# A change to a kernel

A Trainium2 kernel in Tile. Each change is traced through the code before it is run; then its result is given, and at the end why.

## The inputs

From the reference program:

~~~python
D_MODEL = 1024
BATCH = 1
SEQ = 4096
DEPTH = 1
CHUNK = 64
D_MIX = D_MODEL
SB_WIDTH = D_MIX // 2
SB_HEADS = 8
SB_HEAD_DIM = SB_WIDTH // SB_HEADS
SB_QBLOCK = 128
ML_WIDTH = D_MIX - SB_WIDTH
ML_HEADS = 4
ML_HEAD_DIM = ML_WIDTH // ML_HEADS
CONV_K = 4
N_IN = 4 * SB_WIDTH + 5 * ML_WIDTH + 2 * ML_HEADS
EPS = 1e-6
GATE_SCALE = 0.1
kernel_name = "hymba_stickbreaking_mlstm_block"
_drawn_inputs = setup_inputs
def setup_inputs(seed: int = 0) -> dict:
    key = jax.random.key(seed)
    ks = jax.random.split(key, 12)
    x = jax.random.normal(ks[0], (BATCH, SEQ, D_MODEL), jnp.float32)
    norm_g = 1.0 + 0.01 * jax.random.normal(ks[1], (DEPTH, D_MODEL), jnp.float32)
    col_scale = jnp.concatenate([jnp.ones((N_IN - 2 * ML_HEADS,), jnp.float32),
                                 jnp.full((2 * ML_HEADS,), GATE_SCALE, jnp.float32)])
    w_in = jax.random.normal(ks[2], (DEPTH, D_MODEL, N_IN), jnp.float32) * (D_MODEL ** -0.5) * col_scale
    b_igate = 0.1 * jax.random.normal(ks[3], (DEPTH, ML_HEADS), jnp.float32)
    b_fgate = (jnp.linspace(3.0, 6.0, ML_HEADS, dtype=jnp.float32)[None, :]
               + 0.01 * jax.random.normal(ks[4], (DEPTH, ML_HEADS), jnp.float32))
    conv_w = jax.random.normal(ks[5], (DEPTH, CONV_K, 2 * ML_WIDTH), jnp.float32) * (CONV_K ** -0.5)
    conv_b = 0.01 * jax.random.normal(ks[6], (DEPTH, 2 * ML_WIDTH), jnp.float32)
    head_norm_g = 1.0 + 0.01 * jax.random.normal(ks[7], (DEPTH, ML_WIDTH), jnp.float32)
    w_out = jax.random.normal(ks[8], (DEPTH, D_MIX, D_MODEL), jnp.float32) * (D_MIX ** -0.5)
    final_norm_g = 1.0 + 0.01 * jax.random.normal(ks[9], (D_MODEL,), jnp.float32)
    return {"x": x, "norm_g": norm_g, "w_in": w_in, "b_igate": b_igate, "b_fgate": b_fgate,
            "conv_w": conv_w, "conv_b": conv_b, "head_norm_g": head_norm_g,
            "w_out": w_out, "final_norm_g": final_norm_g}
def setup_inputs(seed=0):
    import zlib
    import numpy as np
    out = dict(_drawn_inputs(seed))
    spreads = {}
    factors = {'norm_g': 6.009,
     'b_igate': 200.0,
     'conv_b': 27.427,
     'head_norm_g': 200.0,
     'final_norm_g': 185.208}
    for name, (base, spread) in spreads.items():
        noise = np.random.default_rng([zlib.crc32(name.encode()), seed]).standard_normal(out[name].shape)
        drawn = base * np.exp(spread * noise) if base else spread * noise
        out[name] = __import__('jax').numpy.asarray(drawn.astype(out[name].dtype))
    for name, factor in factors.items():
        out[name] = (out[name] * factor).astype(out[name].dtype)
    return out
~~~

## The kernel

This version passes the check below. Parts that the changes do not touch are left out, as marked.

~~~python
from collections import defaultdict
from contextlib import ExitStack
import concourse.bass as bass
import concourse.tile as tile
from concourse import mybir
from concourse._compat import with_exitstack
from concourse.masks import make_identity
F32 = mybir.dt.float32
F32R = mybir.dt.float32r
F16 = mybir.dt.float16
I32 = mybir.dt.int32
AF = mybir.ActivationFunctionType
# ... lines 13 to 29 left out
T_SLOTS = 12
# ... lines 31 to 60 left out
def dense_pass(ctx, tc, x2, norm_g, win_k, wout_k, fn_g, out2, scr_u, scr_m, dram):
    nc = tc.nc
    V, G, A, PE, SP = nc.vector, nc.gpsimd, nc.scalar, nc.tensor, nc.sync
# ... lines 64 to 80 left out
    V.tensor_scalar(out=gk, in0=gp, scalar1=1.0 / SU, scalar2=None, op0=ALU.mult)
# ... lines 82 to 110 left out
    G.iota(kpos, pattern=[[1, 512]], base=0, channel_multiplier=0, allow_small_or_imprecise_dtypes=True)
    qp0 = pl.tile([128, 1], F32, name="d_qp0")
    G.iota(qp0, pattern=[[0, 1]], base=0, channel_multiplier=1, allow_small_or_imprecise_dtypes=True)
# ... lines 114 to 127 left out
    with tc.For_i(0, SB_H // 2, 1) as pair:
        for odd in range(2):
# ... lines 130 to 132 left out
            with tc.For_i(0, NT, 1) as qb:
# ... lines 134 to 137 left out
                for kb in range(NB - 1, -1, -1):
                    PE.matmul(zps, qT, kT[:, kb * 512:(kb + 1) * 512], start=True, stop=True)
                    A.activation(out=bb, in_=zps, func=AF.Sigmoid, scale=-(SB_D ** -0.5))
                    A.activation(out=ss, in_=zps, func=AF.Sigmoid, scale=SB_D ** -0.5)
# ... lines 142 to 179 left out
        G.tensor_scalar(out=s1, in0=s1, scalar1=1.0 / DM, scalar2=EPS, op0=ALU.mult, op1=ALU.add)
        G.tensor_tensor(out=s1, in0=s1, in1=mh, op=ALU.pow)
        V.scalar_tensor_tensor(out=xt, in0=xt, scalar=s1, in1=fg, op0=ALU.mult, op1=ALU.mult)
        SP.dma_start(out=out2[bass.ds(i * 128, 128), :], in_=xt)
@with_exitstack
def main_pass(ctx, tc, x2, norm_g, win, win_k, b_ig, b_fg, conv_w, conv_b, hn_g, wout_k, fn_g,
              out2, scr_u, scr_m, scr_w, scr_M, scr_E, flag):
    nc = tc.nc
    V, G, A, PE, SP = nc.vector, nc.gpsimd, nc.scalar, nc.tensor, nc.sync
    const = ctx.enter_context(tc.tile_pool(name="const", bufs=1))
    wp = ctx.enter_context(tc.tile_pool(name="wp", bufs=1))
# ... lines 191 to 195 left out
    def ps_tile(tag, shape):
        nb = {"pj": 2, "zu": 3, "at": 1, "o": 2}[tag]
        return pp.tile(shape, F32, tag=tag, name="ps_" + tag, bufs=nb)
    PH = {"kl0": (2560, 1), "kl1": (2560, 1), "v": (2112, 5), "z": (2048, 4), "yx": (2048, 1),
          "bP": (2048, 2), "sA": (2048, 4), "ATh": (2048, 2), "ATl": (2048, 2), "O": (2048, 1),
# ... lines 201 to 204 left out
    def at(g, phase=None, fn=None):
        if phase is None:
            g, phase = g
        acts[g, phase].append(fn)
# ... lines 209 to 229 left out
    def split(h, l, src, eng_l=None):
        A.activation(out=h, in_=src, func=AF.Copy)
        (eng_l or V).tensor_tensor(out=l, in0=src, in1=h.bitcast(F32), op=ALU.subtract)
# ... lines 233 to 235 left out
    class Prep:
        def __init__(self, sid, pieces=None):
            self.sid, self.pieces = sid, pieces
        def top(self):
            m = sm.tile([128, 24], F32, tag="wm", name="wm")
            n = 0
            for r, _, _, _ in self.pieces:
                V.tensor_reduce(out=m[:, n:n + r.shape[1]], in_=r, op=ALU.max, axis=AX.X, apply_absolute_value=True)
                n += r.shape[1]
            mk = m[:, 0:n].rearrange("p (a k) -> p a k", k=KT)
            V.tensor_tensor(out=mk, in0=mk, in1=CT[:, 64:72].unsqueeze(1).to_broadcast([128, n // KT, KT]), op=ALU.mult)
            mx = sm.tile([128, 1], F32, tag="wx", name="wx")
            V.tensor_reduce(out=mx, in_=m[:, 0:n], op=ALU.max, axis=AX.X, apply_absolute_value=True)
            self.mb = sm.tile([128, 128], F32, tag="wmb", name="wmb")
            V.tensor_copy(out=self.mb, in_=mx[:, 0:1].to_broadcast([128, 128]))
        def scale(self):
            ps = ps_tile("zu", [128, 128])
            PE.transpose(ps, self.mb, idf)
            mx = sm.tile([128, 1], F32, tag="wx", name="wx")
            V.tensor_reduce(out=mx, in_=ps, op=ALU.max, axis=AX.X)
            V.tensor_scalar(out=mx, in0=mx, scalar1=1e-30, scalar2=1.0 / W_TOP, op0=ALU.max, op1=ALU.mult)
            V.reciprocal(out=SC[:, self.sid, 0:1], in_=mx)
            V.tensor_scalar(out=SC[:, self.sid, 1:2], in0=mx, scalar1=1.0 / SU, scalar2=None, op0=ALU.mult)
            self.gs = sm.tile([128, KT], F32, tag="wgs", name="wgs")
            V.tensor_scalar(out=self.gs, in0=CT[:, 64:72], scalar1=SC[:, self.sid, 0:1], scalar2=None, op0=ALU.mult)
        def split(self, engines):
            for (r, k0, h, l), e in zip(self.pieces, engines):
                self.mult(r, k0, e)
                A.activation(out=h, in_=r, func=AF.Copy)
                e.tensor_tensor(out=l, in0=r, in1=h, op=ALU.subtract)
        def mult(self, r, k0, e):
            kk, c = r.shape[1], r.shape[2]
            e.tensor_tensor(out=r, in0=r, in1=self.gs[:, k0:k0 + kk].unsqueeze(2).to_broadcast([128, kk, c]), op=ALU.mult)
        def mults(self):
            for r, k0, _, _ in self.pieces:
                self.mult(r, k0, G)
        def highs(self, dsts):
            self.pieces = [(r, k0) + tuple(d()) for (r, k0, _, _), d in zip(self.pieces, dsts)]
# ... lines 274 to 288 left out
    def w_raw(box, rawap):
# ... lines 290 to 292 left out
        box.append(r)
    def w_move(sid, c0, when, dsts):
        prep = Prep(sid)
        raws = [[] for _ in dsts]
        steps = (lambda: prep.top(), lambda: prep.scale(), lambda: prep.mults(), lambda: prep.highs(dsts), lambda: prep.lows())
# ... lines 298 to 301 left out
        at((when[0][0], "post"), fn=begin)
        for w, fn in zip(when[1:], steps):
            at(w, fn=fn)
    def w_first(sid, dst, c0, tag, eng_l=G):
        pieces = []
        for j in range(2):
            r = ph_tile(tag, [128, 4, 128])
            SP.dma_start(out=r, in_=win_k[:, 4 * j:4 * j + 4, c0:c0 + 128])
            pieces.append((r, 4 * j, dst[:, 0, 4 * j:4 * j + 4, :], dst[:, 1, 4 * j:4 * j + 4, :]))
# ... lines 311 to 325 left out
        (eng_l or V).tensor_tensor(out=u[:, 1], in0=src, in1=u[:, 0], op=ALU.subtract)
        u_store(p)
    def x_in(p):
        t = us[p] = stage()
        SP.dma_start(out=t, in_=x2[p * 128:(p + 1) * 128, :])
    rnorm = {}
    def u_stats(p):
        t = us[p]
        ss = rnorm[p] = sm.tile([128, 1], F32, tag="ss", name="ss")
        ss2 = sm.tile([128, 2], F32, tag="ss2", name="ss2")
        for half in range(2):
            A.activation(out=ph_tile("yx", [128, 512]), in_=t[:, half * 512:(half + 1) * 512], func=AF.Square, scale=DM ** -0.5 / SU,
                         accum_out=ss2[:, half:half + 1])
        G.tensor_scalar(out=ss, in0=ss2[:, 0:1], scalar1=ss2[:, 1:2], scalar2=EPS / SU ** 2, op0=ALU.add, op1=ALU.add)
        G.tensor_tensor(out=ss, in0=ss, in1=mhalf[:, 0:1], op=ALU.pow)
    def u_scale(p):
        t = us[p]
        V.tensor_scalar(out=t, in0=t, scalar1=rnorm.pop(p), scalar2=None, op0=ALU.mult)
    ggrid = []
    def grid_consts():
        one = ph_tile("yx", [128, 32])
        gs = const.tile([128, 4, 32], F32R, name="gs")
        V.tensor_reduce(out=one, in_=idf.rearrange("p (a j) -> p j a", a=4), op=ALU.add, axis=AX.X)
        for a in range(4):
            V.tensor_copy(out=gs[:, a, :], in_=one)
        ggrid.append(gs)
# ... lines 352 to 358 left out
    def grid_stats(p):
        t = us[p].rearrange("p (k b i) -> p k b i", k=KT, b=4)
        ss4 = sm.tile([128, 4], F32, tag="ss4", name="ss4")
        for b in range(4):
            A.activation(out=ph_tile("yx", [128, KT, 32]), in_=t[:, :, b, :], func=AF.Square, scale=DM ** -0.5 / SU,
                         accum_out=ss4[:, b:b + 1])
        sq = gq4[p] = sm.tile([128, 2, 4], F32R, tag="sq", name="sq")
        G.tensor_copy(out=sq[:, 0, :], in_=ss4)
        G.tensor_tensor(out=sq[:, 1, :], in0=ss4, in1=sq[:, 0, :].bitcast(F32), op=ALU.subtract)
    def grid_sum(p):
        ps = ps_tile("zu", [128, 2, 4])
# ... lines 370 to 372 left out
        V.tensor_reduce(out=r4, in_=ps.rearrange("p e b -> p b e"), op=ALU.add, axis=AX.X)
        G.tensor_scalar(out=r4, in0=r4, scalar1=EPS / SU ** 2, scalar2=None, op0=ALU.add)
        G.tensor_tensor(out=r4, in0=r4, in1=mhalf, op=ALU.pow)
# ... lines 376 to 388 left out
    def u_T(p, half):
        t, u = us[p], u_of(p)
        ks = slice(4 * half, 4 * half + 4)
        ps = ps_tile("zu", [128, 4, 128])
# ... lines 393 to 396 left out
        V.tensor_tensor(out=u[:, 1, ks, :], in0=ps, in1=u[:, 0, ks, :], op=ALU.subtract)
# ... lines 398 to 401 left out
    def t_quantum(g, wt, B, finish):
        run(g, "pre")
        ps = ps_tile("pj", [128, 512])
# ... lines 405 to 412 left out
        run(g, "post")
    def n_mm(ps, p, w, c0, n, first, last, passes=None):
# ... lines 415 to 421 left out
    def sb_nat(sw, Q, i):
        ps = ps_tile("pj", [128, 512])
# ... lines 424 to 441 left out
    def sb_scales(s):
        for pair in range(2):
            q, k = (inv(WTS[s, f"{n}{pair}"]) for n in "qk")
            for j, f in enumerate((1.0, -1.0)):
                V.tensor_scalar(out=SX[:, s, pair, j:j + 1], in0=q, scalar1=f * SB_D ** -0.5 / S_QKV ** 2, scalar2=k,
                                op0=ALU.mult, op1=ALU.mult)
    def sb_zscales(s):
        for pair in range(2):
            V.tensor_scalar(out=SX[:, s, pair, 2:3], in0=inv(WTS[s, f"z{pair}"]), scalar1=1.0 / (S_QKV * S_A),
                            scalar2=inv(WNS[s]), op0=ALU.mult, op1=ALU.mult)
    def sb_carry(pair):
        G.tensor_copy(out=kh[:, 2 * pair:2 * pair + 2, 0:128], in_=kh[:, 2 * pair:2 * pair + 2, 512:640])
        G.tensor_copy(out=kl[pair][:, :, 0:128], in_=kl[pair][:, :, 512:640])
    def fin_z(sid, key, tag):
        def f(ps):
            t = ph_tile(tag, [128, 512])
            A.activation(out=t, in_=ps, func=AF.Sigmoid, scale=inv(sid))
            if key[0] == "sb":
                c = ph_tile("zc", [128, 512])
                A.activation(out=c, in_=ps, func=AF.Copy, scale=SX[:, key[1] // NB, key[2], 2:3])
# ... lines 462 to 466 left out
    def fin_q(pair):
        def f(ps):
            a, b = 2 * pair, 2 * pair + 1
            lo, hi = slice(0, 64), slice(64, 128)
            A.activation(out=qs[lo, a, :], in_=ps[lo], func=AF.Copy, scale=S_QKV)
            A.activation(out=qs[hi, b, :], in_=ps[hi], func=AF.Copy, scale=S_QKV)
# ... lines 473 to 476 left out
    def fin_k(pair):
        def f(ps):
            a, b = 2 * pair, 2 * pair + 1
            lo, hi = slice(0, 64), slice(64, 128)
            for d, e, h in ((lo, lo, a), (hi, hi, b), (hi, lo, a), (lo, hi, b)):
                A.activation(out=kh[d, h, 128:640], in_=ps[e], func=AF.Copy, scale=S_QKV)
# ... lines 483 to 486 left out
    def fin_v(s, p, ps, scale=S_QKV, gate_scale=None):
        t = ph_tile("v", [128, 4, 128], F16)
        src = ps[:, 0:256].rearrange("p (h d) -> p h d", h=4)
        A.activation(out=t[:, :, 0:64], in_=src, func=AF.Copy, scale=scale)
        V.scalar_tensor_tensor(out=t[:, :, 64:128], in0=src, scalar=scale, in1=t[:, :, 0:64],
# ... lines 492 to 495 left out
    def s1(s, B, u):
        head, half = divmod(u, 2)
        pair, odd = divmod(head, 2)
        z = ps_tile("zu", [128, 2, 256])
# ... lines 500 to 503 left out
        b = ph_tile("bP", [128, 2, 256])
        sg = ph_tile("sA", [128, 2, 256])
        A.activation(out=b, in_=z, func=AF.Sigmoid, scale=SX[:, s, pair, 1:2])
        A.activation(out=sg, in_=z, func=AF.Sigmoid, scale=SX[:, s, pair, 0:1])
# ... lines 508 to 515 left out
        V.tensor_tensor_scan(out=bf, data0=bf, data1=D1[:, ::-1], initial=1.0, op0=ALU.mult, op1=ALU.max)
        G.tensor_tensor(out=sg[:, :, 0:255], in0=sg[:, :, 0:255], in1=b[:, :, 1:256], op=ALU.mult)
# ... lines 518 to 521 left out
    def s2(B, u):
# ... lines 523 to 525 left out
        ps = ps_tile("at", [128, 4, 128])
# ... lines 527 to 532 left out
        h = ph_tile("ATh", [128, 4, 128], F16)
        l = ph_tile("ATl", [128, 4, 128], F16)
        A.activation(out=h[:, i:, :], in_=ps[:, i:, :], func=AF.Copy, scale=S_A)
        V.scalar_tensor_tensor(out=l[:, i:, :], in0=ps[:, i:, :], scalar=S_A, in1=h[:, i:, :], op0=ALU.mult, op1=ALU.subtract)
        ust[B, u] = (h, l)
    otile = {}
    def av(s, head, blocks, first=False):
        o = otile[head]
        for (p, q, t, n) in blocks:
            if p < s * NT:
                continue
            q0 = q * 128
            PE.matmul(o[:, q0:q0 + 128 * n], vt[p][:, head, :], t, start=first, stop=False, skip_group_check=True)
# ... lines 546 to 556 left out
    def s3b(s, B, u):
        head, half = divmod(u, 2)
        if half == 0:
            hl = ust.pop((B, u))
            otile[head] = ps_tile("o", [128, 512])
# ... lines 562 to 571 left out
    def s_flush(B):
        sg = lastd.pop("d")
        ps = ps_tile("at", [128, 4, 128])
        PE.transpose(ps[:, 0, :], sg[:, 1, 128:256], idf)
        h = ph_tile("ATh", [128, 4, 128], F16)
        l = ph_tile("ATl", [128, 4, 128], F16)
        A.activation(out=h[:, 0, :], in_=ps[:, 0, :], func=AF.Copy, scale=S_A)
        V.scalar_tensor_tensor(out=l[:, 0, :], in0=ps[:, 0, :], scalar=S_A, in1=h[:, 0, :], op0=ALU.mult, op1=ALU.subtract)
# ... lines 580 to 591 left out
        V.tensor_tensor(out=t[d], in0=o[d], in1=t[d], op=ALU.add)
# ... lines 593 to 600 left out
    def gate_T(b, which):
        ps = ps_tile("zu", [4, 512])
# ... lines 603 to 612 left out
    def gate_e(b):
        A.activation(out=gt["fa"], in_=gt["fa"], func=AF.Exp, scale=-1.0)
# ... lines 615 to 619 left out
        V.tensor_tensor(out=fm, in0=fm, in1=fa, op=ALU.subtract)
# ... lines 621 to 626 left out
        V.tensor_tensor(out=a, in0=ir, in1=bb, op=ALU.subtract)
# ... lines 628 to 639 left out
        V.tensor_tensor(out=v3(R[0:4]), in0=mp[:, 4 * b:4 * b + 4].unsqueeze(2).to_broadcast([4, 4, 128]), in1=v3(M), op=ALU.subtract)
        V.tensor_tensor(out=v3(R[32:36]), in0=v3(a), in1=v3(M)[:, :, 127:128].to_broadcast([4, 4, 128]), op=ALU.subtract)
        V.scalar_tensor_tensor(out=R[64:68], in0=bb, scalar=-1.0, in1=M, op0=ALU.mult, op1=ALU.subtract)
# ... lines 643 to 646 left out
    def gate_cols(b):
        ps = ps_tile("zu", [128, 4, 128])
# ... lines 649 to 651 left out
        V.tensor_copy(out=COLS[:, 4 * b:4 * b + 4, :, :], in_=src[:, :, 1:4, 0:4])
    ys, mD, mE, mK, mC, mH, mvt = {}, {}, {}, {}, {}, {}, {}
    def fin_conv(sid, s, b, hh, isk):
        grp = (4 if isk else 0) + 2 * s + hh
        hl = halo[:, 2 * hh + isk, :]
        def f(ps):
# ... lines 658 to 662 left out
            A.activation(out=raw[:, 3:515], in_=ps, func=AF.Copy, scale=inv(sid))
            A.activation(out=y, in_=raw[:, 3:515], func=AF.Identity, scale=CT[:, 24 + grp:25 + grp], bias=CT[:, 32 + grp:33 + grp])
# ... lines 665 to 670 left out
    def fin_vo(sw, p, ps):
# ... lines 672 to 674 left out
        A.activation(out=t[:, 0:260].rearrange("p (h e) -> p h e", h=2)[:, :, 0:128],
                     in_=ps[:, 0:256].rearrange("p (h e) -> p h e", h=2), func=AF.Copy, scale=inv(WNS[sw]))
        A.activation(out=t[:, 260:516], in_=ps[:, 256:512], func=AF.Sigmoid, scale=inv(WBS[sw]))
# ... lines 678 to 680 left out
    def ml_load(s, b):
        for hh in range(2):
            h = 2 * s + hh
            mD[hh] = ph_tile("bP", [128, 4, 128])
            mE[hh] = ph_tile("sA", [128, 4, 128])
# ... lines 686 to 692 left out
        V.tensor_tensor(out=D, in0=D, in1=col(b, 2, h).to_broadcast([128, 4, 128]), op=ALU.subtract)
        G.affine_select(out=D, in_=D, pattern=[[0, 4], [1, 128]], base=0, channel_multiplier=-1,
                        compare_op=ALU.is_ge, fill=1e30)
    def ml_exp(hh):
        A.activation(out=mD[hh], in_=mD[hh], func=AF.Exp, scale=-1.0)
    def m1(s, b, hh):
        h = 2 * s + hh
        yq, yk = ys[hh, 0], ys[hh, 1]
        sc = ps_tile("zu", [128, 4, 128])
        kt = ps_tile("at", [128, 4, 128])
# ... lines 703 to 706 left out
        V.tensor_tensor(out=mD[hh], in0=sc, in1=mD[hh], op=ALU.mult)
        kw = ph_tile("ATh", [128, 4, 128])
        V.tensor_tensor(out=kw, in0=kt, in1=col(b, 0, h).to_broadcast([128, 4, 128]), op=ALU.mult)
# ... lines 710 to 712 left out
        V.tensor_copy(out=dec[hh], in_=mE[hh][:, :, 127])
        V.tensor_tensor(out=e, in0=e, in1=ys[hh, 0], op=ALU.mult)
    dec = [const.tile([128, 4], F32, name=f"dec{i}") for i in range(2)]
    def m2(s, b, hh, p0):
# ... lines 717 to 722 left out
        for half, tag in ((0, "o"), (1, "zu")):
            ps = ps_tile(tag, [128, 2, 130])
            for j in range(2):
                c = 2 * half + j
                PE.matmul(ps[:, j, :], mK[hh][:, c, :], vaug(p0 + c, hh), start=True, stop=True)
            for j in range(2):
                c = 2 * half + j
                V.scalar_tensor_tensor(out=C[:, c + 1, :], in0=C[:, c, :], scalar=dec[hh][:, c:c + 1], in1=ps[:, j, :],
                                       op0=ALU.mult, op1=ALU.add)
    def m3(s, b, hh, p0):
        h = 2 * s + hh
        H = ph_tile("ATl", [128, 4, 128])
        dn = sm.tile([128, 4], F32, tag="dn", name="dn")
        bs = sm.tile([128, 4, 6], F32, tag="bs", name="bs")
        mv = sm.tile([128, 4, 2], F32, tag="mv", name="mv")
        qe = mE[hh]
        tiles = []
        for half in range(2):
            ps = ps_tile("zu", [128, 2, 130])
            for j in range(2):
                c = 2 * half + j
                PE.matmul(ps[:, j, :], mD[hh][:, c, :], vaug(p0 + c, hh), start=True, stop=False)
                PE.matmul(ps[:, j, :], qe[:, c, :], mC[hh][:, c, :], start=False, stop=True)
            tiles.append(ps)
            A.activation(out=dn[:, 2 * half:2 * half + 2], in_=ps[:, :, 128], func=AF.Abs)
        V.tensor_tensor(out=dn, in0=dn, in1=COLS[:, 4 * b:4 * b + 4, 1, h], op=ALU.max)
        V.reciprocal(out=dn, in_=dn)
        for c in range(4):
            V.scalar_tensor_tensor(out=H[:, c, :], in0=tiles[c // 2][:, c % 2, 0:128], scalar=dn[:, c:c + 1],
                                   in1=mvt[p0 + c][:, 260 + hh * 128:388 + hh * 128], op0=ALU.mult, op1=ALU.mult)
        for c in range(4):
            V.bn_stats(out=bs[:, c, :], in_=H[:, c, :])
            V.bn_aggr(out=mv[:, c, :], in_=bs[:, c, :])
        rs = sm.tile([128, 4], F32, tag="rs", name="rs")
        G.tensor_scalar(out=rs, in0=mv[:, :, 1], scalar1=EPS, scalar2=None, op0=ALU.add)
        G.tensor_tensor(out=rs, in0=rs, in1=mhalf, op=ALU.pow)
        mH[hh] = (H, mv, rs)
    def m3b(hh):
        H, mv, rs = mH[hh]
        for c in range(4):
            V.tensor_scalar(out=H[:, c, :], in0=H[:, c, :], scalar1=mv[:, c, 0:1], scalar2=rs[:, c:c + 1],
                            op0=ALU.subtract, op1=ALU.mult)
    def m4(s, b, hh):
        h = 2 * s + hh
        H = mH[hh][0]
        ps = ps_tile("at", [128, 4, 128])
        for c in range(4):
            PE.transpose(ps[:, c, :], H[:, c, :], idf)
        z = zs.pop(("ml", hh))
        V.scalar_tensor_tensor(out=z, in0=ps.rearrange("p c l -> p (c l)"), scalar=CT[:, 96 + h:97 + h], in1=z,
                               op0=ALU.mult, op1=ALU.mult)
        mix_store(z, b, 4 + h)
    WT, WN, WB = {}, {}, {}
    WTS, WNS, WBS = {}, {}, {}
    def sb_cols(s):
        return {"z0": C_SBZ + 256 * s, "z1": C_SBZ + 256 * s + 128, "q0": C_SBQ + 256 * s, "q1": C_SBQ + 256 * s + 128,
                "k0": C_SBK + 256 * s, "k1": C_SBK + 256 * s + 128}
    def ml_cols(s):
        return {"z0": C_MZ + 256 * s, "z1": C_MZ + 256 * s + 128, "q0": C_MQ + 256 * s, "q1": C_MQ + 256 * s + 128,
                "k0": C_MK + 256 * s, "k1": C_MK + 256 * s + 128}
    ORD = ["z0", "z1", "q0", "k0", "q1", "k1"]
    ORD2 = ["q0", "k0", "q1", "k1", "z0", "z1"]
    def sb_g(B):
        return SB_SLOTS * B
    def ml_g(B):
        return SB_TOTAL + ML_SLOTS * B
    c_g = SB_TOTAL + ML_TOTAL
    def blk_g(Q):
        return sb_g(Q) if Q < 2 * NB else ml_g(Q - 2 * NB)
    for B in range(2 * NB):
        s = B // NB
        for u in range(8):
            g = sb_g(B) + 5 + u
            at(g, "pre", lambda s=s, B=B, u=u: s1(s, B, u))
            at(g, "mid", lambda B=B, u=u: s1b(B, u))
            at(g + 2, "pre", lambda B=B, u=u: s2(B, u))
            at(g + 3, "pre", lambda s=s, B=B, u=u: s3(s, B, u))
            at(g + 3, "mid", lambda s=s, B=B, u=u: s3b(s, B, u))
        nxt = (B + 1) % NB != 0
        for pair in range(2):
            g = sb_g(B) + 8 + 4 * pair
            if nxt:
                at(g, "mid", lambda pair=pair: sb_carry(pair))
# ... lines 806 to 812 stand in the diff
    at(g + 3, "pre", lambda: s_flush2(2 * NB - 1))
    for p in range(4, 128 + 4):
        Q, i = divmod(p, 4)
        gq = blk_g(Q - 1)
        if p < NT:
            if Q == 1:
                at(gq + i, "pre", lambda p=p: x_in(p))
                at(gq + 1 + i, "pre", lambda p=p: (u_stats(p), u_scale(p)))
                gu = gq + i + 3
                at(gu, "pre", lambda p=p: u_T(p, 0))
                at(gu, "mid", lambda p=p: u_T(p, 1))
                at(gu, "post", lambda p=p: u_store(p))
            else:
                at(gq + i - 2, "pre", lambda p=p: x_grid(p))
                at(gq + i, "pre", lambda p=p: grid_stats(p))
                at(gq + i + 1, "mid", lambda p=p: grid_sum(p))
                at(gq + i + 2, "pre", lambda p=p: grid_scale(p))
                gu = gq + i + 2
                at(gu, "mid", lambda p=p: grid_T(p))
                at(gu + 1, "mid", lambda p=p: u_split(p, V if p % 2 else G))
        elif p < 128:
            at(gq + 1 + i, "pre", lambda p=p: u_load(p))
    for b in range(NB):
        g = sb_g(NB + b)
        at(g, "pre", lambda b=b: gate_T(b, 0))
        at(g + 1, "pre", lambda b=b: gate_T(b, 1))
        at(g + 2, "mid", lambda b=b: gate_e(b))
        at(g + 4, "pre", lambda b=b: gate_ln(b))
        at(g + 4, "mid", lambda: G.memset(R, 0.0))
        at(g + 5, "pre", lambda b=b: gate_rows(b))
        at(g + 6, "pre", lambda b=b: gate_max(b))
        at(g + 7, "mid", lambda b=b: gate_args(b))
        at(g + 10, "mid", lambda b=b: gate_exp(b))
        at(g + 11, "pre", lambda b=b: gate_cols(b))
    for B in range(2 * NB):
        s, b = divmod(B, NB)
        g = ml_g(B)
        p0 = 4 * (2 * NB + B)
        at(g + 5, "post", lambda s=s, b=b: ml_load(s, b))
        for hh in range(2):
            at(g + 6 + hh, "post", lambda s=s, b=b, hh=hh: ml_prep(s, b, hh))
            at(g + 7 + hh, "mid", lambda hh=hh: ml_exp(hh))
            at(g + 7 + hh, "mid", lambda hh=hh: m_qe(hh))
            at(g + 8 + hh, "post", lambda s=s, b=b, hh=hh: m1(s, b, hh))
            at(g + 10 + hh, "pre", lambda s=s, b=b, hh=hh, p0=p0: m2(s, b, hh, p0))
            at(g + 11 + hh, "mid", lambda s=s, b=b, hh=hh, p0=p0: m3(s, b, hh, p0))
            at(g + 12 + hh, "mid", lambda hh=hh: m3b(hh))
            at(g + 14 + hh, "pre", lambda s=s, b=b, hh=hh: m4(s, b, hh))
    def dst_T(key):
        def f():
            WT[key] = wt_tile()
            return WT[key][:, 0], WT[key][:, 1]
        return f
    def dst_N(store, sw, tag, i):
        def f():
            if sw not in store:
                store[sw] = wn_tile(tag)
            return [store[sw][:, j, :, 128 * i:128 * i + 128] for j in range(2)]
        return f
    for name in ORD:
        WTS[0, name] = new_sid()
    WNS[0] = new_sid()
    def steps(g, *offs):
        return [(g + o, ph) for o, ph in offs]
    for sw in range(1, 4):
        cols = sb_cols(sw) if sw < 2 else ml_cols(sw - 2)
        sb = sw < 3
        for i, name in enumerate(ORD):
            gi = blk_g(NB * sw - 7 + i)
            WTS[sw, name] = new_sid()
            if sb:
                when = steps(gi, (0, "pre"), (1, "pre"), (2, "mid"), (2, "post"), (6, "pre"), (6, "post"))
            else:
                when = steps(gi, (4, "pre"), (5, "mid"), (6, "mid"), (6, "post"), (8, "pre"), (8, "post"))
            w_move(WTS[sw, name], cols[name], when, [dst_T((sw, name))])
        gi = blk_g(NB * sw - 1)
        nx = gi + (SB_SLOTS if sb else ML_SLOTS)
        c0 = C_SBV + 256 * sw if sw < 2 else C_MV + 256 * (sw - 2)
        WNS[sw] = new_sid()
        w_move(WNS[sw], c0, steps(gi, (-1, "pre"), (1, "pre"), (2, "mid"), (2, "post"), (4, "mid"), (4, "post")),
               [dst_N(WN, sw, "wna", i) for i in range(2)])
        if sw > 1:
# ... lines 895 to 897 left out
            lo = (4, "post") if sw == 2 else (2, "mid")
            w_move(WBS[sw], c0, steps(nx, (-2, "pre"), (-1, "mid"), (0, "mid"), (0, "post"), hi, lo),
# ... lines 900 to 902 left out
    def total_top(src, n, top, out_scale, out_back, back):
        ps = ps_tile("zu", [128, 8])
        PE.matmul(ps[:, 0:n], ones, src, start=True, stop=True)
        mx = sm.tile([128, 1], F32, tag="wx", name="wx")
        V.tensor_reduce(out=mx, in_=ps[:, 0:n], op=ALU.max, axis=AX.X)
        V.tensor_scalar(out=mx, in0=mx, scalar1=1e-30, scalar2=1.0 / top, op0=ALU.max, op1=ALU.mult)
        V.reciprocal(out=out_scale, in_=mx)
        V.tensor_scalar(out=out_back, in0=mx, scalar1=back, scalar2=None, op0=ALU.mult)
    def wo_top(i):
        box = []
        def ld():
            r = stage()
            SP.dma_start(out=r, in_=wout_k[:, i, :])
            box.append(r)
        at(g3 + 2 * i, "pre", ld)
        at(g3 + 2 * i + 1, "mid", lambda: V.tensor_reduce(out=wom[:, i:i + 1], in_=box.pop(), op=ALU.max, axis=AX.X,
# ... lines 919 to 922 left out
    TW = []
    def tw_alloc():
        for _ in range(3):
            TW.append([wp.tile([128, 4, 512], F16, tag="wT", name="wT", bufs=T_SLOTS) for _ in range(2)])
        t = wp.tile([128, 2, 4, 512], F16, tag="wna", name="wna", bufs=2)
        TW.append([t[:, 0], t[:, 1]])
    at(g3 + 17, "post", tw_alloc)
    def wo_build(j, g):
        w, ops, tmp = [], {}, {}
        def ld():
            for k in (j, 4 + j):
                r = stage()
                SP.dma_start(out=r, in_=wout_k[:, k, :])
                w.append(r)
        def scale(i):
            A.activation(out=w[i], in_=w[i], func=AF.Copy, scale=SO[:, 0:1])
            ops.update({0: w[0][:, 0:512]} if i == 0 else {2: w[1][:, 0:512], 4: w[1][:, 512:1024]})
# ... lines 940 to 972 left out
        at(g + 3, "pre", lambda: scale(0))
        at(g + 4, "pre", lambda: scale(1))
        at(g + 5, "post", lambda: combine(0))
# ... lines 976 to 979 left out
        for o, gw in (((0, 2), (6, "post")), ((4, 1), (7, "mid")), ((3, 5), (8, "pre")), ((6,), (8, "mid"))):
# ... lines 981 to 984 left out
    def tw_load(o):
# ... lines 986 to 988 left out
        TW.append(t)
# ... lines 990 to 1003 left out
    def m_load(p):
        mt[p] = []
        for i in (2 * p, 2 * p + 1):
# ... lines 1007 to 1011 left out
            for j in range(2):
                t = ph_tile("zv"[p % 2], [128, 4, 128])
                SP.dma_start(out=t, in_=scr_m[i, :, 4 * j:4 * j + 4, :])
                mt[p].append(t)
# ... lines 1016 to 1025 left out
    def m_scale(p, js):
        for j in js:
            A.activation(out=mt[p][j], in_=mt[p][j], func=AF.Copy, scale=un[p][:, 4:5])
    def m_combine(p):
# ... lines 1030 to 1033 left out
        else:
            s1, s3, s2, s4 = (ph_tile("sA", [128, 4, 128]) for _ in range(4))
        G.tensor_tensor(out=s1, in0=a21, in1=a22, op=ALU.add)
        G.tensor_tensor(out=s2, in0=s1, in1=a11, op=ALU.subtract)
        G.tensor_tensor(out=s4, in0=a12, in1=s2, op=ALU.subtract)
        G.tensor_tensor(out=s3, in0=a11, in1=a21, op=ALU.subtract)
# ... lines 1040 to 1057 left out
        V.scalar_tensor_tensor(out=t, in0=ps, scalar=un[p][:, 5:6], in1=t, op0=ALU.mult, op1=ALU.add)
    def c_square(p, i, half):
# ... lines 1060 to 1062 left out
        A.activation(out=ph_tile("kl0", [128, 512]), in_=xt[t][:, half * 512:(half + 1) * 512], func=AF.Square, scale=DM ** -0.5,
# ... lines 1064 to 1067 left out
    def c_step(p, o):
        if o == 0:
            cps[p] = [ps_tile(tag, [128, 512]) for tag in ("pj", "o", "zu")]
# ... lines 1071 to 1095 left out
        G.tensor_scalar(out=ss, in0=ss2[:, 0:1], scalar1=ss2[:, 1:2], scalar2=EPS, op0=ALU.add, op1=ALU.add)
        G.tensor_tensor(out=ss, in0=ss, in1=mhalf[:, 0:1], op=ALU.pow)
# ... lines 1098 to 1102 left out
            V.scalar_tensor_tensor(out=hsl, in0=hsl, scalar=ss, in1=fng[half], op0=ALU.mult, op1=ALU.mult)
            if i == NT - 1:
                SP.dma_start(out=out2[i * 128:(i + 1) * 128, half * 512:(half + 1) * 512], in_=hsl)
        if i < NT - 1:
            SP.dma_start(out=out2[i * 128:(i + 1) * 128, :], in_=t)
    seq = []
    for p in range(NP):
        seq += [(p, 0), (p - 1, 6)] if p else [(p, 0)]
        seq += [(p, o) for o in ((1, 2, 3, 4, 5) if p < NP - 1 else (1, 3, 2, 5, 4, 6))]
    where = {po: n for n, po in enumerate(seq)}
    def atp(t, fn):
        at(c_g + t // 2, "mid" if t % 2 else "pre", fn)
    for p in range(NP):
        t0 = where[p, 0]
        for i in (2 * p, 2 * p + 1):
            atp(t0 - 5, lambda i=i: x_load(i))
        atp(t0 - 15, lambda p=p: m_load(p))
        atp(t0 - 12, lambda p=p: m_top(p, (0, 1)))
        atp(t0 - 10, lambda p=p: m_top(p, (2, 3)))
        atp(t0 - 8, lambda p=p: m_bound(p))
        atp(t0 - 7, lambda p=p: m_scale(p, (2, 3)))
        atp(t0 - 6, lambda p=p: m_scale(p, (0, 1)))
        atp(t0 - 6, lambda p=p: m_combine(p))
        atp(t0 - 5, lambda p=p: m_high(p, (0, 2, 6)))
        atp(t0 - 3, lambda p=p: m_high(p, (1, 3)))
        atp(t0 - 2, lambda p=p: m_high(p, (4, 5)))
        atp(t0 - 2, lambda p=p: m_low(p, (0, 1)))
        atp(t0 - 1, lambda p=p: m_low(p, (2, 3)))
        atp(t0, lambda p=p: m_low(p, (4, 5, 6)))
        n = where[p, 4] + 1 if p == NP - 1 else where[p, 5] + 1
        atp(n, lambda p=p: c_norm(2 * p))
        atp(n + 1, lambda p=p: c_out(2 * p))
        n = where[p, 6] + 1
        atp(n, lambda p=p: c_norm(2 * p + 1))
        atp(n + 1, lambda p=p: c_out(2 * p + 1))
    with tc.manual_schedule():
        x_in(0)
        crow = ph_tile("O", [128, 3, 128])
        A.dma_start(out=crow[0:8, 0, :], in_=norm_g[0].rearrange("(g p) -> g p", p=128))
        G.memset(mhalf, -0.5)
        A.activation(out=mp[:, 0:1], in_=mhalf[0:4, 0:1], func=AF.Square)
        make_identity(nc, idf)
        pn = WN[0] = wn_tile("wna")
        for name in ORD:
            WT[0, name] = wt_tile()
        vraw = wp.tile([128, KT, 264], F32, tag="wna", name="vraw", bufs=2)
        for j in range(2):
            SP.dma_start(out=vraw[:, 4 * j:4 * j + 4, 0:256], in_=win_k[:, 4 * j:4 * j + 4, C_SBV:C_SBV + 256])
        SP.dma_start(out=vraw[:, :, 256:264], in_=win_k[:, :, C_G:C_G + 8])
        x_in(1)
        pv = Prep(WNS[0], [])
        V.memset(acc, 0.0)
        G.memset(D1, 0.0)
        G.memset(ones, 1.0)
        G.memset(D1[:, 255:256], 1.0)
        V.memset(mp[:, 0:1], 0.0)
        V.memset(R, 0.0)
        def consts(j, n, c):
            ps = ps_tile("zu", [128, 128])
            PE.transpose(ps[:, 0:n], crow[0:n, j, :], idf[0:n, 0:n])
            V.tensor_copy(out=CT[:, c:c + n], in_=ps[:, 0:n])
        def wfill(name, tag):
            return w_first(WTS[0, name], WT[0, name], sb_cols(0)[name], tag)
        u32 = {}
        def u_first(p):
            t, u = us.pop(p), u_of(p)
            u32[p] = wt_tile().rearrange("p a k t -> p (a k t)").bitcast(F32).rearrange("p (k t) -> p k t", k=KT)
            for half in range(2):
                ks = slice(4 * half, 4 * half + 4)
                ps = ps_tile("zu", [128, 4, 128])
                for k in range(4):
                    c = (4 * half + k) * 128
                    PE.transpose(ps[:, k, :], t[:, c:c + 128], idf)
                if half:
                    A.activation(out=u32[p][:, ks, :], in_=ps, func=AF.Copy)
                else:
                    V.tensor_copy(out=u32[p][:, ks, :], in_=ps)
        def u_parts(p, eng):
            u = u_of(p)
            A.activation(out=u[:, 0], in_=u32[p], func=AF.Copy)
# ... lines 1183 to 1190 stand in the diff
            fin_v(0, p, vps.pop(p), SV[:, 0:1], 1.0 / SU)
        def v_top():
            m = sm.tile([128, 24], F32, tag="wm", name="wm")
            V.tensor_reduce(out=m[:, 0:KT], in_=vraw, op=ALU.max, axis=AX.X, apply_absolute_value=True)
            mx = sm.tile([128, 1], F32, tag="wx", name="wx")
            V.tensor_reduce(out=mx, in_=m[:, 0:KT], op=ALU.max, axis=AX.X)
            pv.mb = sm.tile([128, 128], F32, tag="wmb", name="wmb")
            V.tensor_copy(out=pv.mb, in_=mx[:, 0:1].to_broadcast([128, 128]))
        def v_scale():
            pv.scale()
            V.tensor_scalar(out=SV, in0=SC[:, WNS[0], 0:1], scalar1=S_QKV, scalar2=None, op0=ALU.mult)
        def gk(k0):
            return CT[:, 64 + k0:68 + k0].unsqueeze(2).to_broadcast([128, 4, 264])
        warm = ps_tile("o", [128, 512])
        for i in range(WARM):
            PE.matmul(warm[:, 0:128], idf, idf, start=True, stop=True)
# ... lines 1207 to 1252 stand in the diff
        sb_zero(0)
        sb_zero(1)
        SP.dma_start(out=crow[0:32, 1, :], in_=conv_w[0].rearrange("t (g p) -> (t g) p", p=128))
        SP.dma_start(out=crow[32:40, 1, :], in_=conv_b[0].rearrange("(g p) -> g p", p=128))
# ... lines 1257 to 1274 stand in the diff
        at(10, "post", lambda: G.tensor_tensor(out=pn[:, 1], in0=vraw, in1=pn[:, 0], op=ALU.subtract))
        def const_rest():
            consts(1, 40, 0)
            consts(2, 4, 96)
            grid_consts()
            kc = CT[:, 0:40].rearrange("p (t g) -> p t g", t=5)[:, :, 4:8]
            V.tensor_scalar(out=kc, in0=kc, scalar1=128.0 ** -0.5, scalar2=None, op0=ALU.mult)
        at(6, "mid", const_rest)
        for Q in range(4 * NB):
            g = blk_g(Q)
            sw = Q // NB
            b = Q % NB
            if sw < 2:
                sid = {name: WTS[sw, name] for name in ORD}
                fin = {"z0": fin_z(sid["z0"], ("sb", Q, 0), "z"), "z1": fin_z(sid["z1"], ("sb", Q, 1), "z"),
                       "q0": fin_q(0), "q1": fin_q(1), "k0": fin_k(0), "k1": fin_k(1)}
                order = ORD if Q else ORD2
            else:
                s = sw - 2
                sid = {name: WTS[sw, name] for name in ORD}
                fin = {"z0": fin_z(sid["z0"], ("ml", 0), "zml"), "z1": fin_z(sid["z1"], ("ml", 1), "zml"),
                       "q0": fin_conv(sid["q0"], s, b, 0, 0), "k0": fin_conv(sid["k0"], s, b, 0, 1),
                       "q1": fin_conv(sid["q1"], s, b, 1, 0), "k1": fin_conv(sid["k1"], s, b, 1, 1)}
                order = ORD if Q == 2 * NB else ORD2
            for i, name in enumerate(order):
                t_quantum(g + (i if Q else 2 + i), WT[sw, name], Q, fin[name])
            if Q == 0:
                continue
            if sw < 2:
                for i in range(4):
                    gi = g + 6 + i // 2
                    run(gi, "pre" if i % 2 == 0 else "mid")
                    sb_nat(sw, Q, i)
                    if i % 2:
                        run(gi, "post")
            else:
                for i in range(4):
                    gi = g + 6 + i
                    run(gi, "pre")
                    ps = ps_tile("pj", [128, 512])
                    n_mm(ps, 4 * Q + i, WN[sw], 0, 256, True, True)
                    run(gi, "mid")
                    n_mm(ps, 4 * Q + i, WB[sw], 256, 256, True, True)
                    fin_vo(sw, 4 * Q + i, ps)
                    run(gi, "post")
        at(c_g + 2, "post", load_fng)
        def flag_max(src, dst, n):
            pt = ps_tile("zu", [n, src.shape[0]])
            PE.transpose(pt, src, idf[0:src.shape[0], 0:src.shape[0]])
            V.tensor_reduce(out=dst, in_=pt, op=ALU.max, axis=AX.X)
        at(c_g + 8, "mid", lambda: flag_max(acc, accT, 2))
        at(c_g + 9, "mid", lambda: flag_max(accT, flag, 1))
        for n, (p, o) in enumerate(seq):
            run(c_g + n // 2, "mid" if n % 2 else "pre")
            c_step(p, o)
            if n % 2:
                run(c_g + n // 2, "post")
        for g in range(c_g + len(seq) // 2, c_g + len(seq) // 2 + 4):
            for phase in ("pre", "mid", "post"):
                run(g, phase)
        assert not acts, list(acts)[:10]
_INS = ["x", "norm_g", "w_in", "b_igate", "b_fgate", "conv_w", "conv_b", "head_norm_g", "w_out", "final_norm_g"]
_OUTS = [((1, 4096, 1024), "float32")]
def kernel(**inputs):
    import numpy as _np
    import concourse.bacc as _bacc
    import concourse.tile as _tile
    from concourse import mybir as _mybir
    from concourse.bass_utils import run_bass_kernel_spmd as _run
    nc = _bacc.Bacc("TRN2", target_bir_lowering=False, num_devices=1)
    arrays, args = {}, []
    for name in _INS:
        a = _np.ascontiguousarray(inputs[name])
        arrays[f"in_{name}_dram"] = a
        args.append(nc.dram_tensor(f"in_{name}_dram", a.shape, _mybir.dt.from_np(a.dtype), kind="ExternalInput").ap())
    for i, (shape, dtype) in enumerate(_OUTS):
        dt = _mybir.dt.from_np(_np.dtype(dtype))
        args.append(nc.dram_tensor(f"out_{i}_dram", shape, dt, kind="ExternalOutput").ap())
    with _tile.TileContext(nc) as tc:
        hymba_kernel(tc, *args)
# ... lines 1355 to 1357 left out
~~~

## The check

Each version is built for the chip and then run in the instruction-level simulator with its race detector on. The run must end, and the outputs must be finite and agree with the reference within bounds. A version can fail by a data race, a semaphore race, a deadlock, NaN or inf, wrong values, a read of memory that it has not written, or a refusal by the build. The simulator fills memory that was never written with NaN and refuses most reads of bytes that still belong to an earlier tile. Tile gives a tile its slot at its first write; tiles of one tag take their slots in the order in which the code first writes them, while other ready work may be reordered; a deadlock over slots is found when the kernel is built.

## Change 1, to the kernel above

~~~diff
--- before.py
+++ after.py
@@ -806,7 +806,6 @@
             elif B + 1 < 2 * NB:
                 at(g, "mid", lambda pair=pair: sb_zero(pair))
     at(sb_g(0) + 4, "pre", lambda: sb_scales(0))
-    at(sb_g(0) + 5, "post", lambda: sb_zscales(0))
     at(sb_g(NB) - 1, "post", lambda: (sb_scales(1), sb_zscales(1)))
     g = sb_g(2 * NB) + 5
     at(g + 1, "mid", lambda: s_flush(2 * NB - 1))
@@ -1183,8 +1182,8 @@
             eng.tensor_tensor(out=u[:, 1], in0=u32[p], in1=u[:, 0], op=ALU.subtract)
             u_store(p)
         vps = {}
-        def v_mm(p):
-            ps = vps[p] = ps_tile("pj", [128, 512])
+        def v_mm(p, tag):
+            ps = vps[p] = ps_tile(tag, [128, 512])
             for k in range(KT):
                 PE.matmul(ps[:, 0:264], u32[p][:, k, :], vraw[:, k, :], start=(k == 0), stop=(k == KT - 1))
         def v_fin(p):
@@ -1207,46 +1206,43 @@
         u_stats(0)
         u_scale(0)
         consts(0, KT, 64)
-        u_first(0)
-        u_stats(1)
-        x_in(2)
-        qk = [wfill("q0", "ATh")]
-        x_in(3)
-        qk += [wfill("k0", "ATl"), wfill("q1", "bP"), wfill("k1", "sA")]
         V.tensor_tensor(out=vraw[:, 0:4], in0=vraw[:, 0:4], in1=gk(0), op=ALU.mult)
         G.tensor_tensor(out=vraw[:, 4:8], in0=vraw[:, 4:8], in1=gk(4), op=ALU.mult)
+        u_first(0)
+        x_in(2)
+        x_in(3)
+        qk = [wfill("q0", "ATh"), wfill("k0", "ATl"), wfill("q1", "bP"), wfill("k1", "sA")]
+        u_stats(1)
         u_scale(1)
-        v_mm(0)
+        v_mm(0, "pj")
+        u_stats(2)
         u_first(1)
+        u_scale(2)
         v_top()
-        u_stats(2)
-        v_mm(1)
+        v_mm(1, "pj")
+        u_stats(3)
+        u_first(2)
+        u_scale(3)
         v_scale()
+        v_mm(2, "o")
         v_fin(0)
-        u_scale(2)
-        u_first(2)
-        u_stats(3)
+        u_first(3)
+        qk[0].top()
         v_fin(1)
-        qk[0].top()
+        u_parts(0, G)
+        u_parts(1, G)
         run(0, "pre")
-        v_mm(2)
+        v_mm(3, "o")
         run(0, "mid")
         run(0, "post")
+        qk[0].scale()
+        qk[0].split([V, V])
+        v_fin(2)
+        u_parts(2, V)
+        u_parts(3, G)
+        qk[1].top()
+        v_fin(3)
         run(1, "pre")
-        qk[0].scale()
-        u_scale(3)
-        u_first(3)
-        qk[0].split([G, V])
-        u_parts(0, V)
-        u_parts(1, V)
-        v_fin(2)
-        qk[1].top()
-        v_mm(3)
-        qk[1].scale()
-        qk[1].split([G, V])
-        u_parts(2, V)
-        v_fin(3)
-        u_parts(3, V)
         run(1, "mid")
         run(1, "post")
         sb_alloc()
@@ -1257,18 +1253,21 @@
         SP.dma_start(out=crow[0:4, 2, :], in_=hn_g[0].rearrange("(g p) -> g p", p=128))
         SP.dma_start(out=gb[:, 0:1], in_=b_ig.rearrange("o h -> h o"))
         SP.dma_start(out=gb[:, 1:2], in_=b_fg.rearrange("o h -> h o"))
-        qk[2].top()
-        at(2, "mid", qk[2].scale)
-        at(2, "mid", lambda: qk[2].split([G, V]))
-        at(2, "post", qk[3].top)
-        at(3, "mid", qk[3].scale)
-        at(3, "mid", lambda: qk[3].split([G, V]))
+        at(2, "mid", qk[1].scale)
+        at(2, "mid", lambda: qk[1].split([V, V]))
+        at(2, "mid", qk[2].top)
+        at(3, "mid", qk[2].scale)
+        at(3, "mid", lambda: qk[2].split([G, V]))
+        at(3, "mid", qk[3].top)
+        at(4, "pre", qk[3].scale)
+        at(4, "pre", lambda: qk[3].split([G, V]))
         for i, name in enumerate(("z0", "z1")):
             box = []
-            at(2, "pre", lambda i=i, name=name, box=box: box.append(wfill(name, ("ATh", "ATl")[i])))
-            at(3 + i, "post" if i == 0 else "pre", lambda box=box: box[0].top())
-            at(4 + i, "mid", lambda box=box: box[0].scale())
-            at(4 + i, "mid", lambda box=box: box[0].split([G, V]))
+            at(2, "post", lambda i=i, name=name, box=box: box.append(wfill(name, ("ATh", "ATl")[i])))
+            at(4 + i, "mid" if i == 0 else "pre", lambda box=box: box[0].top())
+            at(5 + i, "pre", lambda box=box: box[0].scale())
+            at(5 + i, "pre", lambda box=box: box[0].split([G, V]))
+        at(6, "pre", lambda: sb_zscales(0))
         vs = vraw.rearrange("p k c -> p (k c)")
         at(8, "mid", lambda: G.tensor_scalar(out=vs, in0=vs, scalar1=SC[:, WNS[0], 0:1], scalar2=None, op0=ALU.mult))
         at(10, "pre", lambda: A.activation(out=pn[:, 0], in_=vraw, func=AF.Copy))
~~~

### Trace

**Step 1. Hunks in order.**
- Hunk 1 drops `at(sb_g(0) + 5, "post", lambda: sb_zscales(0))`. It touches `SX[..., 2:3]`.
- Hunk 2 gives `v_mm` a tag, so the accumulators of pieces 2 and 3 go to PSUM tag "o".
- Hunk 3 reorders the prologue: the `vraw` multiplies, `u_first`, `u_stats`, `u_scale`, `v_mm`, `v_fin`, `u_parts`, and `qk[0]`/`qk[1]` top, scale and split. Among the tags are ATh, ATl, bP, sA, wT, pj, o, v.
- Hunk 4 moves `qk[1]` to slot 2, `qk[2]` to (3,"mid") and `qk[3]` to (4,"pre"). It moves the z0/z1 load, top, scale and split, and puts `sb_zscales(0)` at (6,"pre").

**Step 2. PSUM tags.** `ps_tile` gives pj 2 slots and o 2 slots. `warm` takes the first "o" tile, `v_mm(2, "o")` the second, and `v_mm(3, "o")` the third, which reuses the slot of `warm`. The last write to `warm` lies far earlier on the same queue. `v_fin(2)` and `v_fin(3)` both come before `run(1, "pre")`, and `s3b` for u=0 opens its "o" tile only at slot 8. In pj, `v_mm(0)` and `v_mm(1)` are finished by `v_fin(0)` and `v_fin(1)` before `t_quantum` at slot 2 asks for one. Each output is 264 fp32 = 1056 bytes, inside a 2 KiB bank. No cycle shows.

**Step 3. Prologue reads.** Is each source written first?
- The `vraw` multiplies read `CT[:, 64:72]`, and `consts(0, KT, 64)` still precedes them.
- `u_first(1)` follows `u_scale(1)`, `u_first(2)` follows `u_scale(2)`, and `u_first(3)` follows `u_scale(3)`.
- `v_mm(p)` follows `u_first(p)` for all four p.
- `v_top()` precedes `v_scale()`, which writes `SV` before `v_fin(0)` uses `SV[:, 0:1]`.
- `u_parts` for 0 to 3 all run before slot 2, where the first quantum reads u.

All of these hold in text order. The G route in `u_parts` uses `u32` and `u`, both in SBUF, so GpSimd is legal. The slots behind `stage()` are not printed.

**Step 4. Weights against quanta.** For Q=0 the order is `ORD2` at `g + 2 + i`: q0 at 2, k0 at 3, q1 at 4, k1 at 5, z0 at 6, z1 at 7. The splits are q0 in the prologue, k0 at (2,"mid"), q1 at (3,"mid"), k1 at (4,"pre"), z0 at (5,"pre") and z1 at (6,"pre"). Each is earlier than its quantum.

**Step 5. Raw tile slots.** z0 reuses ATh (2 slots) at (2,"post"), after q0's split. z1 reuses ATl (2 slots) at (2,"post"), after k0's split at (2,"mid"). `s1` takes bP and sA at slot 5, after q1's split at 3 and k1's at (4,"pre"). `s2` for u=0 takes ATh and ATl at slot 7, after z0's and z1's splits. The slots free up in time.

**Step 6. z scales.** `sb_zscales(0)` reads `inv(WTS[0, "z0"])`, `inv(WTS[0, "z1"])` and `inv(WNS[0])`. z0's scale is at (5,"pre"). z1's scale is at (6,"pre"), appended in the loop before `at(6, "pre", lambda: sb_zscales(0))`. With the list run from its front, z1's scale comes first. The use, `scale=SX[:, key[1] // NB, key[2], 2:3]` in `fin_z`, is at the end of quantum 6. This closes.

**Step 7. q/k scales.** Who writes what `sb_scales(0)` reads? The retained line is `at(sb_g(0) + 4, "pre", lambda: sb_scales(0))`, with `sb_g(0)` = 0, so its key is (4,"pre"). For pair 1 it reads `inv(WTS[0, "q1"])` and `inv(WTS[0, "k1"])`. `inv` itself is left out; `Prep.scale` writes the only printed back-scale, `SC[:, self.sid, 1:2]`.
- q1 is `qk[2]`, scaled at (3,"mid"), which is earlier.
- k1 is `qk[3]`. It was scaled at (3,"mid"); the change writes `at(4, "pre", qk[3].scale)`, the same key (4,"pre").

`at` does `acts[g, phase].append(fn)`. `sb_scales(0)` is appended while the tables are built, before `with tc.manual_schedule():`. `qk[3].scale` is appended inside that block, so the list at (4,"pre") holds `sb_scales(0)` ahead of `qk[3].scale` and the split.

**Step 8. Could `run` take the list in another order?** The body of `run` is left out. The list at (2,"mid") holds `qk[1].scale` and then its split, and the split reads `self.gs`, which only `scale` writes. The passing code had the same pair at `4 + i, "mid"`: `box[0].scale()` and then `box[0].split([G, V])`. A reversed order would fail there with no `gs`, so lists run from the front.

**Step 9. Effect with numbers.** At `run(4, "pre")`, `sb_scales(0)` emits for pair 1 two `V.tensor_scalar` with `scalar2=k`, where k is the k1 column of `SC`. On every partition that column has no printed writer yet. Its producer, `V.tensor_scalar(out=SC[:, self.sid, 1:2], ...)`, is emitted later on the same Vector queue. VectorE is strict FIFO as the Trainium skill's TensorE clock-gate page gives it, and a dependency tracker sees only a later write after this read. So no schedule puts the value there first. k1's sid comes from its own `new_sid()` among the first seven, so no earlier weight is shown to have filled it. An initial fill of `SC` would sit in unprinted lines; none is seen.

**Step 10. Consequence.** The never-written column holds NaN in the simulator. If the read were let through, `SX[:, 0, 1, 0:2]` would take it, and `s1` for heads 2 and 3 would feed it to Sigmoid as `scale=SX[:, s, pair, 1:2]`. Nothing rewrites `SX` for s=0. Were `SC` filled beforehand, the same fault would give finite wrong values.

**Step 11. Weighing.** The tag, slot and PSUM moves close on the printed lines. The z scales were moved behind their last producer, but the q/k scales were left at a key that now also holds k1's producer, appended later. That fault is certain on every schedule. The first event is a Vector read of a never-written column at slot 4. The forecast is failure by a read of unwritten memory.

Verdict before the run: it reads memory that it has not written, or goes out of bounds (chance of passing: 5 in 100).

### Result

The version read memory that it had not written, or went out of bounds.

~~~text
RuntimeError: Attempt to read data for sbuf tensor SC_87 (id: 7) accessed memory that's uninitialized
~~~

## Trying a fix

Step 7 found this fault. The message's `SC_87` is the tensor `SC`; its uninitialized bytes are k1's back-scale column, read by `sb_scales(0)` at (4,"pre") ahead of `qk[3].scale`, which the change appended later to that same list. The 87 and the id 7 only label the tensor.

~~~diff
--- before.py
+++ after.py
@@ -806,5 +806,5 @@
             elif B + 1 < 2 * NB:
                 at(g, "mid", lambda pair=pair: sb_zero(pair))
-    at(sb_g(0) + 4, "pre", lambda: sb_scales(0))
+    at(sb_g(0) + 4, "mid", lambda: sb_scales(0))
     at(sb_g(NB) - 1, "post", lambda: (sb_scales(1), sb_zscales(1)))
     g = sb_g(2 * NB) + 5
~~~

At (4,"mid") all four q/k scales of sweep 0 have been emitted, the last being k1's at (4,"pre"). The first reader of the results, `s1` for u=0, runs at (5,"pre"), so the window is met. `sb_zscales(0)` at (6,"pre") already follows z1's scale. No tile is added. The remaining risk is a second fault after slot 4, which the stopped run may have hidden. Chance of passing: 90 in 100.

The patched version passed the check.

The run confirms that with `sb_scales(0)` at (4,"mid") the check passes, and that no second fault in slot 4 or later stops the version; the patched version was not run on a chip. The patch cures the fault by emitting the reads after their last producer, and gives up no part of the change. Registering `sb_scales(0)` at (4,"pre") after `qk[3].scale`, inside `with tc.manual_schedule():`, would do the same.

## Why change 1 failed

The deciding rule comes from the code: `at` appends, and entries of one key run in the order in which they were appended (`run` itself is not printed). Before the change, `qk[3].scale` stood at (3, "mid"), two phases ahead of its reader, so the order within a list did not matter.

A chip would be harmed too (not run). Tile's tracking cannot order a write ahead of a read that the code emits first. Whatever SBUF held would scale the Sigmoids of heads 2 and 3.

The trace in hindsight. The forecast was right, and by the right cause. Step 7 decided it: it compared the key of the kept `sb_scales(0)` with the new key of `qk[3].scale` and noticed which was appended first. Step 8 inferred the hidden body of `run` from the passing pair of `box[0].scale()` and `box[0].split([G, V])`, and the results agree. Step 9 took `inv` to read `SC[:, self.sid, 1:2]` without seeing it, which the message and the pass of the patched version support. The message also settles step 10's doubt about an earlier fill of `SC`. The patched version keeps the "o" tiles, the slot moves and the z-scale order, so the conclusions of steps 2 to 6 held in the check.

To carry over. When a change moves a producer to a later slot of a callback schedule, find every kept consumer of its result. The producer's key must not come after the consumer's; if the two now share a key, compare the order in which they are appended, including which registrations happen in an earlier section of the code.
